# A change to a kernel

A Trainium2 kernel in Tile for eight cores. Each change is traced through the code before it is run; then its result is given, and at the end why.

## The inputs

From the reference program:

~~~python
D_MODEL = 1024
BATCH = 1
SEQ = 1024
DEPTH = 2
CTX_LEN = 256
GRID_W = 64
N_MIXERS = 2
N_ATTN_LAYERS = (DEPTH + 1) // 2
N_SSD_LAYERS = DEPTH // 2
EPS = 1e-6
ATTN_HEAD_DIM = 64
ATTN_HEADS = D_MODEL // ATTN_HEAD_DIM
ATTN_KV_HEADS = 4
ATTN_GROUP = ATTN_HEADS // ATTN_KV_HEADS
ATTN_WIDTH = ATTN_HEADS * ATTN_HEAD_DIM
ATTN_KV_WIDTH = ATTN_KV_HEADS * ATTN_HEAD_DIM
ATTN_IN = 2 * ATTN_WIDTH + 2 * ATTN_KV_WIDTH
WINDOW = 128
BLOCK = 128
ROPE_BASE = 10000.0
SSD_WIDTH = 2 * D_MODEL
SSD_HEAD_DIM = 64
SSD_HEADS = SSD_WIDTH // SSD_HEAD_DIM
SSD_GROUPS = 8
SSD_HEADS_PER_GROUP = SSD_HEADS // SSD_GROUPS
SSD_STATE = 128
SSD_CONV = 5
SSD_CHUNK = 128
SSD_CONV_DIM = SSD_WIDTH + 2 * SSD_GROUPS * SSD_STATE
SSD_IN = SSD_WIDTH + SSD_CONV_DIM + 2 * SSD_HEADS
kernel_name = "hybrid_swa_ssd_diffusion_prefix"
_drawn_inputs = setup_float32
def setup_float32(seed: int = 0) -> dict:
    key = jax.random.key(0)
    ks = jax.random.split(key, 20)
    f32 = jnp.float32
    nrm = lambda k, shape, s: jax.random.normal(k, shape, f32) * s
    dt0 = jnp.exp(jax.random.uniform(ks[12], (N_SSD_LAYERS, 2, SSD_HEADS), f32,
                                     math.log(1e-3), math.log(1e-1)))
    return {
        'x': nrm(ks[0], (BATCH, SEQ, D_MODEL), 1.0),
        'c': nrm(ks[1], (BATCH, D_MODEL), 1.0),
        'ctx': nrm(ks[2], (BATCH, CTX_LEN, D_MODEL), 1.0),
        'c_ctx': nrm(ks[3], (D_MODEL,), 1.0),
        'w_ada': nrm(ks[4], (DEPTH, D_MODEL, 3 * D_MODEL), 0.5 * D_MODEL ** -0.5),
        'b_ada': nrm(ks[5], (DEPTH, 3 * D_MODEL), 0.02),
        'attn_w_in': nrm(ks[6], (N_ATTN_LAYERS, D_MODEL, ATTN_IN), D_MODEL ** -0.5),
        'attn_sink': nrm(ks[7], (N_ATTN_LAYERS, ATTN_HEADS), 0.5),
        'attn_w_out': nrm(ks[8], (N_ATTN_LAYERS, ATTN_WIDTH, D_MODEL), ATTN_WIDTH ** -0.5),
        'ssd_w_in': nrm(ks[9], (N_SSD_LAYERS, D_MODEL, SSD_IN), D_MODEL ** -0.5),
        'ssd_conv_w': nrm(ks[10], (N_SSD_LAYERS, SSD_CONV, SSD_CONV_DIM), SSD_CONV ** -0.5),
        'ssd_conv_b': nrm(ks[11], (N_SSD_LAYERS, SSD_CONV_DIM), 0.02),
        'ssd_dt_bias': dt0 + jnp.log(-jnp.expm1(-dt0)),
        'ssd_a_log': jnp.log(jax.random.uniform(ks[13], (N_SSD_LAYERS, 2, SSD_HEADS), f32, 1.0, 16.0)),
        'ssd_d': 1.0 + nrm(ks[14], (N_SSD_LAYERS, SSD_HEADS), 0.1),
        'ssd_norm_w': 1.0 + nrm(ks[15], (N_SSD_LAYERS, SSD_WIDTH), 0.1),
        'ssd_w_out': nrm(ks[16], (N_SSD_LAYERS, SSD_WIDTH, D_MODEL), SSD_WIDTH ** -0.5),
        'final_norm_w': 1.0 + nrm(ks[17], (D_MODEL,), 0.1),
    }
def setup_float32(seed=0):
    import zlib
    import numpy as np
    out = dict(_drawn_inputs(seed))
    spreads = {}
    factors = {'ctx': 3.868, 'attn_sink': 8.0, 'ssd_conv_b': 6.717, 'ssd_d': 4.949}
    for name, (base, spread) in spreads.items():
        noise = np.random.default_rng([zlib.crc32(name.encode()), seed]).standard_normal(out[name].shape)
        drawn = base * np.exp(spread * noise) if base else spread * noise
        out[name] = __import__('jax').numpy.asarray(drawn.astype(out[name].dtype))
    for name, factor in factors.items():
        out[name] = (out[name] * factor).astype(out[name].dtype)
    return out
def setup_inputs():
    return {k: jnp.asarray(v).astype(jnp.bfloat16) for k, v in setup_float32(0).items()}
~~~

## The kernel

This version passes the check below.

~~~python
import math
import ml_dtypes
import numpy as np
import concourse.bass as bass
from concourse import mybir
AF = mybir.ActivationFunctionType
OP = mybir.AluOpType
AX = mybir.AxisListType
BF = mybir.dt.bfloat16
F32 = mybir.dt.float32
RG = [list(range(8))]
EPS = 1e-6
NEG = -1e30
P = 128
def input_shard_spec():
    return {
        "w_ada": (None, None, ("core_a", "core_b", "hbm")),
        "b_ada": (None, ("core_a", "core_b", "hbm")),
    }
def _consts():
    i = np.arange(P)
    row, col = i[:, None], i[None, :]
    ident = (row == col).astype(np.float32)
    low = np.where(row >= col, 0.0, NEG)
    upp = np.where(row <= col, 0.0, NEG)
    U = (row <= col).astype(np.float32)
    L = (row >= col).astype(np.float32)
    GT = (row > col).astype(np.float32)
    LT = (row < col).astype(np.float32)
    rot = np.zeros((P, P), np.float32)
    for m in range(P):
        b, d = m // 32, m % 32
        if d < 16:
            rot[b * 32 + d + 16, m] = -1.0
        else:
            rot[b * 32 + d - 16, m] = 1.0
    hiA = np.tile((col >= 64), (P, 1)).astype(np.float32)
    loB = np.tile((col < 64), (P, 1)).astype(np.float32)
    row0 = np.zeros((P, P), np.float32)
    row0[0, :] = 1.0
    rotk = rot.copy()
    rotk[64:, :] = 0
    rotk[:, 64:] = 0
    ones = np.ones((P, P), np.float32)
    names = ["ident", "low", "upp", "U", "L", "GT", "LT", "rot", "hiA", "loB", "row0", "rotk", "ones"]
    mats = [ident, low, upp, U, L, GT, LT, rot, hiA, loB, row0, rotk, ones]
    packed = np.concatenate(mats, axis=1).astype(ml_dtypes.bfloat16)
    idx = {n: k for k, n in enumerate(names)}
    pos = np.arange(1024)
    rowp, colp = pos // 64, pos % 64
    cs = np.zeros((P, 2, 1024), np.float32)
    inv = 10000.0 ** (-np.arange(0, 32, 2, dtype=np.float32) / 32)
    for p in range(P):
        d = p % 64
        ps = rowp if d < 32 else colp
        ang = ps.astype(np.float32) * inv[(d % 32) % 16]
        cs[p, 0] = np.cos(ang)
        cs[p, 1] = np.sin(ang)
    return packed, idx, cs.astype(ml_dtypes.bfloat16)
def kernel(tc, ins, outs):
    nc = tc.nc
    mm = nc.tensor.matmul
    LNEXP, SILU = "natural_log_exp_and_others", "silu_and_others"
    sync_dep = mybir.DependencyInfo(mybir.DependencyClass.Sync, mybir.DependencyReason.DATA)
    nosync = mybir.DependencyInfo(mybir.DependencyClass.NoSync, mybir.DependencyReason.DATA)
    tab = {"mark": None, "seen": []}
    def queue_after(after, before):
        tc.add_manual_dep(after, before.name, nosync, reason="issue order")
    def phase(name):
        i = nc.scalar.preload_act_table_set(name)
        i = getattr(i, "ins", i)
        for j in tab["seen"]:
            queue_after(i, j)
        if tab["mark"] is not None:
            queue_after(i, tab["mark"])
        tab["mark"], tab["seen"] = i, []
    def act(out, in_, func, **kw):
        i = nc.scalar.activation(out, in_, func, **kw)
        if func in (AF.Exp, AF.Ln, AF.Silu):
            if tab["mark"] is not None:
                queue_after(i.ins, tab["mark"])
            tab["seen"].append(i.ins)
        return i
    V = nc.vector
    G = nc.gpsimd
    out = outs[0]
    packed, CI, cs = _consts()
    cb_d = nc.inline_tensor(packed, name="cbf")
    cs_d = nc.inline_tensor(cs, name="csn")
    pid = nc.sync.partition_id()
    def ds(off, mul, n):
        return bass.ds(pid * mul + off, n)
    import contextlib
    with contextlib.ExitStack() as st:
        sb = st.enter_context(tc.sbuf_pool(name="sb", bufs=1))
        stl = contextlib.ExitStack()
        pl = stl.enter_context(tc.sbuf_pool(name="pl", bufs=1, side="right"))
        wk = stl.enter_context(tc.sbuf_pool(name="wk", bufs=2, side="right"))
        sta = contextlib.ExitStack()
        pa = sta.enter_context(tc.sbuf_pool(name="pa", bufs=1))
        wka = sta.enter_context(tc.sbuf_pool(name="wka", bufs=2))
        dma = nc.sync.dma_start
        dma2 = nc.scalar.dma_start
        crows = sb.tile([16, P], BF, name="crows")
        cbt = sb.tile([P, len(CI), P], BF, name="cbt")
        cbs = cb_d[:, :].rearrange("p (n f) -> p n f", f=P)
        idt = sb.tile([P, P], BF, name="idt")
        wada = [(pa if l == 0 else pl).tile([P, 9, 384], BF, name=f"wada{l}") for l in range(2)]
        dma(out=crows[0:8, :], in_=ins["c"][0, :].rearrange("(k p) -> k p", p=P))
        dma2(out=crows[8:16, :], in_=ins["c_ctx"][:].rearrange("(k p) -> k p", p=P))
        dma2(out=idt[:], in_=cbs[:, CI["ident"], :])
        for l in range(2):
            (V if l == 0 else G).memset(wada[l][:, 8, :], 0.0)
        dma(out=wada[0][:, 0:8, :], in_=ins["w_ada"][0].rearrange("(k p) c -> p k c", p=P))
        dma(out=wada[0][0:1, 8, :], in_=ins["b_ada"][0:1, :])
        ident = idt[:]
        xs_in = pa.tile([P, 10, 1024], BF, name="xs_in")
        dma(out=xs_in[:, 8:10, :], in_=ins["ctx"][0].rearrange("(t p) d -> p t d", p=P))
        cft = sb.tile([P, 4, P], F32, name="cft")
        C = lambda n: cbt[:, CI[n], :]
        identf, Uf, Lf, onesf = (cft[:, j, :] for j in range(4))
        win = pa.tile([P, 8, 3, P], BF, name="win")
        wi = ins["attn_w_in"][0].rearrange("(k p) c -> p k c", p=P)
        pid2 = pid >> 1
        dma(out=win[:, :, 0, :], in_=wi[:, :, ds(0, 128, 128)])
        dma(out=win[:, :, 1, 0:64], in_=wi[:, :, bass.ds(pid2 * 64 + 1024, 64)])
        dma(out=win[:, :, 1, 64:128], in_=wi[:, :, bass.ds(pid2 * 64 + 1280, 64)])
        gated = []
        def xload(t):
            gated.append(dma(out=xs_in[:, t : t + 2, :], in_=ins["x"][0, t * P : (t + 2) * P, :].rearrange("(t p) d -> p t d", p=P)))
        xload(0)
        gated.append(dma(out=win[:, :, 2, :], in_=wi[:, :, ds(1536, 128, 128)]))
        xload(2)
        xload(4)
        xload(6)
        gated.append(dma(out=cbt[:], in_=cbs))
        cst = pa.tile([P, 2, 1024], BF, name="cst")
        gated.append(dma(out=cst[:], in_=cs_d[:, :, :]))
        V.tensor_copy(identf, ident)
        sinkb = sb.tile([P, 2], BF, name="sinkb")
        dma(out=sinkb[:], in_=ins["attn_sink"][0, ds(0, 2, 2)].partition_broadcast(P))
        xo_l = pl.tile([P, 1024], BF, name="xo_l")
        xo_c = pl.tile([P, 1024], BF, name="xo_c")
        G.memset(xo_c[:], 0.0)
        dma(out=xo_l[:], in_=ins["x"][0, ds(0, 128, 128), :])
        dma(out=xo_c[0:32, :], in_=ins["ctx"][0, ds(0, 32, 32), :])
        dma(out=wada[1][0:1, 8, :], in_=ins["b_ada"][1:2, :])
        dma(out=wada[1][:, 0:8, :], in_=ins["w_ada"][1].rearrange("(k p) c -> p k c", p=P))
        wout = pl.tile([P, 8, 1024], BF, name="wout")
        dma(out=wout[:], in_=ins["attn_w_out"][0].rearrange("(k p) c -> p k c", p=P))
        sw = ins["ssd_w_in"][0].rearrange("(k p) c -> p k c", p=P)
        wzd = sb.tile([P, 8, 264], BF, name="wzd")
        dma(out=wzd[:, :, 0:256], in_=sw[:, :, ds(0, 256, 256)])
        for d in range(2):
            dma(out=wzd[:, :, 256 + 4 * d : 260 + 4 * d], in_=sw[:, :, ds(6144 + 32 * d, 4, 4)])
        wx = sb.tile([P, 8, 4, P], BF, name="wx")
        dma(out=wx[:, :, 0:2, :].rearrange("p k a b -> p k (a b)"), in_=sw[:, :, ds(2048, 256, 256)])
        dma(out=wx[:, :, 2, :], in_=sw[:, :, ds(4096, 128, 128)])
        dma(out=wx[:, :, 3, :], in_=sw[:, :, ds(5120, 128, 128)])
        crw = sb.tile([8, 512], BF, name="crw")
        V.memset(crw[:], 0.0)
        cw = ins["ssd_conv_w"][0]
        cbv = ins["ssd_conv_b"]
        for o, off, n, mul in ((0, 0, 256, 256), (256, 2048, 128, 128), (384, 3072, 128, 128)):
            dma(out=crw[0:5, o : o + n], in_=cw[:, ds(off, mul, n)])
            dma(out=crw[5:6, o : o + n], in_=cbv[:, ds(off, mul, n)])
        dma(out=crw[6:7, 0:256], in_=ins["ssd_norm_w"][:, ds(0, 256, 256)])
        dtb = sb.tile([P, 2, 4], BF, name="dtb")
        alog = sb.tile([P, 2, 4], BF, name="alog")
        dskip = sb.tile([P, 4], BF, name="dskip")
        for d in range(2):
            dma(out=dtb[:, d, :], in_=ins["ssd_dt_bias"][0, d, ds(0, 4, 4)].partition_broadcast(P))
            dma(out=alog[:, d, :], in_=ins["ssd_a_log"][0, d, ds(0, 4, 4)].partition_broadcast(P))
        dma(out=dskip[:], in_=ins["ssd_d"][0, ds(0, 4, 4)].partition_broadcast(P))
        fw = sb.tile([P, 1024], BF, name="fw")
        dma(out=fw[:], in_=ins["final_norm_w"][:].partition_broadcast(P))
        modT = [sb.tile([P, 24, 2], F32, name=f"modT{l}") for l in range(2)]
        sil = sb.tile([P, 2, 9], BF, name="sil")
        V.memset(sil[:], 1.0)
        epst = sb.tile([P, 1], F32, name="epst")
        V.memset(epst[:], EPS)
        def adaln(l, ps, tag="m_ps", bufs=1):
            m_ps = ps.tile([P, 3, 2], F32, name="m_ps", tag=tag, bufs=bufs)
            for j in range(3):
                for k in range(9):
                    mm(m_ps[:, j, :], lhsT=wada[l][:, k, j * P : (j + 1) * P], rhs=sil[:, :, k], start=(k == 0), stop=(k == 8))
            mine = sb.tile([P, 6], F32, name=f"mine{l}")
            ev = V.tensor_copy(mine[:], m_ps[:].rearrange("p j v -> p (j v)"))
            mg = modT[l][:].rearrange("p (r j) v -> p r (j v)", j=3)
            with tc.collective(replica_groups=RG, shared_outs=[mg], sems=1) as cc:
                (s,) = cc.sems
                cc.remote_dma_broadcast_einops(mg, mine[:], remote_sem=s, repeat="R p f -> S p R f")
                cc.wait_inc(s, 16, acquire=[mg])
            mo = V.tensor_scalar_add(modT[l][:, 8:16, :], modT[l][:, 8:16, :], 1.0)
            return ev, mo
        uT = pa.tile([P, 8, 1280], BF, name="uT")
        ss = sb.tile([P, 10], F32, name="ss")
        rst = sb.tile([P, 10], F32, name="rst")
        xTo = pl.tile([P, 8, 160], BF, name="xTo")
        gT = pl.tile([P, 8, 160], BF, name="gT")
        qa = pl.tile([P, 2, 1280], BF, name="qa")
        ka = pl.tile([P, 1282], BF, name="ka")
        G.memset(qa[64:128, :, :], 1.0)
        G.memset(ka[64:128, :], 0.0)
        G.memset(ka[0:64, 1280:1282], 0.0)
        vA = pl.tile([P, 10, 64], BF, name="vA")
        def project(g0, n, ps):
            pj = []
            for ct in range(3):
                p_ = ps.tile([P, 512], F32, name="pj", bufs=3)
                for k in range(8):
                    mm(p_[:, 0:n], lhsT=win[:, k, ct, :], rhs=uT[:, k, g0 : g0 + n], start=(k == 0), stop=(k == 7))
                pj.append(p_)
            lat = g0 < 1024
            raw = wka.tile([P, 2, 512], BF, name="raw")
            act(raw[:, 0, 0:n], pj[0][:, 0:n], AF.Copy)
            V.tensor_copy(raw[:, 1, 0:n], pj[1][:, 0:n])
            if lat:
                r0 = g0 // 128
                act(gT[:, r0 : r0 + 4, 0:128], pj[2][:].rearrange("p (r f) -> p r f", f=128), AF.Silu)
            else:
                act(gT[:, :, 128:160], pj[2][:, 0:256].rearrange("p (r f) -> p r f", f=32), AF.Copy)
            if lat:
                rp = ps.tile([P, 2, 512], F32, name="rp", bufs=1)
                mm(rp[:, 0, :], lhsT=C("rot"), rhs=raw[:, 0, :], start=True, stop=True)
                mm(rp[:, 1, :], lhsT=C("rotk"), rhs=raw[:, 1, :], start=True, stop=True)
                for i in (1, 0):
                    np_ = P if i == 0 else 64
                    t1 = wka.tile([P, 512], BF, name="t1")
                    t2 = wka.tile([P, 512], BF, name="t2")
                    G.tensor_tensor(t1[0:np_], raw[0:np_, i, :], cst[0:np_, 0, g0 : g0 + 512], OP.mult)
                    V.tensor_tensor(t2[0:np_], rp[0:np_, i, :], cst[0:np_, 1, g0 : g0 + 512], OP.mult)
                    if i == 0:
                        for h in range(2):
                            V.tensor_tensor(qa[0:64, h, g0 : g0 + n], t1[64 * h : 64 * h + 64], t2[64 * h : 64 * h + 64], OP.add)
                    else:
                        V.tensor_tensor(ka[0:64, g0 : g0 + n], t1[0:64], t2[0:64], OP.add)
            else:
                for h in range(2):
                    V.tensor_copy(qa[0:64, h, g0 : g0 + n], raw[64 * h : 64 * h + 64, 0, 0:n])
                V.tensor_copy(ka[0:64, g0 : g0 + n], raw[0:64, 1, 0:n])
            vt = ps.tile([P, 4, P], BF, name="vt", tag="m_ps", bufs=1)
            for t in range(n // 128):
                nc.tensor.transpose(vt[:, t, :], raw[:, 1, t * P : (t + 1) * P], ident)
            t0 = g0 // 128
            V.tensor_copy(vA[:, t0 : t0 + n // 128, :], vt[:, 0 : n // 128, 64:128])
        phase(SILU)
        cwT = sb.tile([P, 4, 8], F32, name="cwT")
        diag = sb.tile([P, 4, 5, P], BF, name="diag")
        dT = sb.tile([P, 2], F32, name="dT")
        diagD = sb.tile([P, 2, P], BF, name="diagD")
        Aneg = sb.tile([P, 8], F32, name="Aneg")
        gbc = sb.tile([P, 1024], F32, name="gbc")
        with tc.psum_pool(name="ps0", bufs=1) as ps0:
            c_ps = ps0.tile([P, 16], BF, name="c_ps", tag="m_ps", bufs=1)
            nc.tensor.transpose(c_ps[:], crows[:], ident[0:16, 0:16])
            act(sil[:, :, 0:8], c_ps[:].rearrange("p (v k) -> p v k", v=2), AF.Silu)
            phase(LNEXP)
            ev, mo = adaln(0, ps0)
            for dd in gated:
                tc.add_manual_dep(dd.ins, ev.ins.name, sync_dep, reason="after modulation send")
            def stats(g0, g1, behind=()):
                for t in range(g0, g1):
                    if t % 2 == 0:
                        scr = wka.tile([P, 1024], BF, name="scr", bufs=1)
                        i = act(scr[:], xs_in[:, t, :], AF.Square, accum_out=ss[:, t : t + 1])
                    else:
                        scr2 = wka.tile([P, 1024], BF, name="scr2", bufs=1)
                        i = V.scalar_tensor_tensor(scr2[:], xs_in[:, t, :], 1.0, xs_in[:, t, :], OP.mult, OP.mult, accum_out=ss[:, t : t + 1])
                    for b in behind:
                        if b.ins.engine == i.ins.engine:
                            queue_after(i.ins, b.ins)
                act(rst[:, g0:g1], ss[:, g0:g1], AF.Ln, scale=1.0 / 1024, bias=epst[:])
                act(rst[:, g0:g1], rst[:, g0:g1], AF.Exp, scale=-0.5)
            late = []
            def norm(g0, g1):
                ev = []
                for t in range(g0, g1):
                    if t % 2 == 0:
                        late[:] = [G.tensor_scalar(xs_in[:, t, :], xs_in[:, t, :], rst[:, t : t + 1], 1.0, OP.mult, OP.mult)]
                    else:
                        V.tensor_scalar_mul(xs_in[:, t, :], xs_in[:, t, :], rst[:, t : t + 1])
                n = (g1 - g0) * P
                v = 0 if g0 < 8 else 1
                for kk in range(0, 8, 2):
                    tp = ps0.tile([P, 2, 512], BF, name="tp", bufs=2)
                    for k in (kk, kk + 1):
                        for t in range(g0, g1):
                            nc.tensor.transpose(tp[:, k - kk, (t - g0) * P : (t - g0 + 1) * P], xs_in[:, t, k * P : (k + 1) * P], ident)
                    for k in (kk, kk + 1):
                        o = uT[:, k, g0 * P : g1 * P]
                        if k % 2 == 0:
                            ev.append(V.tensor_scalar(o, tp[:, 0, 0:n], modT[0][:, 8 + k, v : v + 1], modT[0][:, k, v : v + 1], OP.mult, OP.add))
                        else:
                            ev.append(act(o, tp[:, 1, 0:n], AF.Identity, scale=modT[0][:, 8 + k, v : v + 1], bias=modT[0][:, k, v : v + 1]))
                return ev
            stats(8, 10)
            ev = norm(8, 10)
            project(1024, 256, ps0)
            stats(0, 4, [mo] + ev)
            norm(0, 4)
            stats(4, 8)
            phase(SILU)
            act(gT[:, :, 128:160], gT[:, :, 128:160], AF.Silu)
            project(0, 512, ps0)
            norm(4, 8)
            for i in (
                G.tensor_scalar(ka[64:65, 1280:1282], sinkb[64:65, :], 8.0, 1.0, OP.mult, OP.mult),
                G.tensor_copy(Uf, C("U")),
                G.tensor_copy(Lf, C("L")),
                G.tensor_copy(onesf, C("ones")),
            ):
                queue_after(i.ins, late[0].ins)
            project(512, 512, ps0)
        phase(LNEXP)
        sta.close()
        stb = contextlib.ExitStack()
        pb = stb.enter_context(tc.sbuf_pool(name="pb", bufs=1, reuse_waits="tile"))
        act(Aneg[:], alog[:].rearrange("p a b -> p (a b)"), AF.Exp)
        G.tensor_scalar(Aneg[:], Aneg[:], -1.0, 1.0, OP.mult, OP.mult)
        oT = pl.tile([P, 8, 160], BF, name="oT")
        with tc.psum_pool(name="ps2", bufs=1) as ps2:
            units = [(b, h) for b in [8, 9] + list(range(8)) for h in range(2)]
            live = {}
            def keys(b):
                lo, hi = (max(0, b - 1), min(8, b + 2)) if b < 8 else (8, 8)
                return lo, hi, list(range(lo, hi)) + [8, 9]
            def scores(u):
                b, h = units[u]
                lo, hi, kts = keys(b)
                nl = (hi - lo) * P
                W = nl + 256
                bs = slice(b * P, (b + 1) * P)
                s1 = ps2.tile([P, 1024], F32, name="s1", tag="s1", bufs=2)
                cut = []
                for o, n, src in ((0, nl, lo * P), (nl, 256, 1024), (W, 1, 1280 + h)):
                    while n > 0:
                        m = min(512 - (o % 512), n)
                        cut.append((o, m, src))
                        o, src, n = o + m, src + m, n - m
                for a, m, src in cut:
                    masks = []
                    for kt in kts:
                        if b < 8 and kt < 8 and kt != b:
                            s0, s1_ = max(kt * P, src), min((kt + 1) * P, src + m)
                            if s0 < s1_:
                                masks.append((a + s0 - src, s1_ - s0, "upp" if kt < b else "low", s0 - kt * P))
                    mm(s1[:, a : a + m], lhsT=qa[:, h, bs], rhs=ka[:, src : src + m], start=True, stop=not masks)
                    for i, (ma, mn, nm, mo) in enumerate(masks):
                        mm(s1[:, ma : ma + mn], lhsT=ident, rhs=C(nm)[:, mo : mo + mn], start=False, stop=i == len(masks) - 1)
                st3 = wk.tile([P, 4], F32, name="st3", bufs=4)
                V.tensor_reduce(st3[:, 0:1], s1[:, 0 : W + 1], AX.X, OP.max)
                V.tensor_scalar_mul(st3[:, 1:2], st3[:, 0:1], -0.125)
                p_ = wk.tile([P, 641], BF, name="p_", bufs=3)
                act(p_[:, 0 : W + 1], s1[:, 0 : W + 1], AF.Exp, scale=0.125, bias=st3[:, 1:2], accum_out=st3[:, 2:3])
                V.reciprocal(st3[:, 3:4], st3[:, 2:3])
                live[u] = [p_, st3]
            def turn(u):
                b, h = units[u]
                nk = len(keys(b)[2])
                pp = ps2.tile([P, 5, P], BF, name="pp", tag="pp", bufs=2)
                for i in range(nk):
                    nc.tensor.transpose(pp[:, i, :], live[u][0][:, i * P : (i + 1) * P], ident)
                pT = wk.tile([P, 5, P], BF, name="pT", bufs=3)
                if u % 4 == 3:
                    V.tensor_copy(pT[:, 0:nk], pp[:, 0:nk])
                else:
                    act(pT[:, 0:nk], pp[:, 0:nk], AF.Copy)
                live[u].append(pT)
            def values(u):
                b, h = units[u]
                kts = keys(b)[2]
                _, st3, pT = live.pop(u)
                if h == 0:
                    live["os", b] = wk.tile([P, P], BF, name="os", bufs=2)
                os_ = live["os", b]
                po = ps2.tile([P, 64], F32, name="po", tag="o", bufs=2)
                for i, kt in enumerate(kts):
                    mm(po[:], lhsT=pT[:, i, :], rhs=vA[:, kt, :], start=(i == 0), stop=(i == len(kts) - 1))
                V.tensor_scalar_mul(os_[:, 64 * h : 64 * h + 64], po[:], st3[:, 3:4])
                if h == 1:
                    ot = ps2.tile([P, P], BF, name="ot", tag="o", bufs=2)
                    nc.tensor.transpose(ot[:], live.pop(("os", b))[:], ident)
                    if b < 8:
                        V.tensor_tensor(oT[:, b, 0:128], ot[:], gT[:, b, 0:128], OP.mult)
                    else:
                        rs = slice(4 * (b - 8), 4 * (b - 8) + 4)
                        V.tensor_tensor(oT[:, rs, 128:160], ot[:].rearrange("p (r f) -> p r f", f=32), gT[:, rs, 128:160], OP.mult)
            for u in range(len(units) + 2):
                if u < len(units):
                    scores(u)
                if 0 <= u - 1 < len(units):
                    turn(u - 1)
                if 0 <= u - 2 < len(units):
                    values(u - 2)
                if u == 6:
                    adaln(1, ps2, "o", 2)
                if u == 10:
                    for k in range(0, 8, 4):
                        xp_ = ps2.tile([P, 4, 160], BF, name="xp_", tag="o", bufs=2)
                        for i in range(4):
                            ks = slice((k + i) * P, (k + i + 1) * P)
                            nc.tensor.transpose(xp_[:, i, 0:128], xo_l[:, ks], ident)
                            nc.tensor.transpose(xp_[:, i, 128:160], xo_c[:, ks], ident[:, 0:32])
                        act(xTo[:, k : k + 4, :], xp_[:], AF.Copy)
        oR = pl.tile([P, 8, 160], BF, name="oR")
        with tc.collective(replica_groups=RG, shared_outs=[oR[:]], sems=1) as cc:
            (s,) = cc.sems
            cc.remote_dma_broadcast_einops(oR[:], oT[:], remote_sem=s, rearrange="R p S f -> S p R f")
            cc.wait_inc(s, 16, acquire=[oR[:]])
        hT = pl.tile([P, 8, 160], F32, name="hT")
        u1 = pl.tile([P, 8, 160], BF, name="u1")
        hres = sb.tile([P, 1024], F32, name="hres")
        with tc.psum_pool(name="ps3", bufs=2) as ps3:
            sq = pl.tile([P, 8, 160], BF, name="sq")
            mp = ps3.tile([P, 160], F32, name="mp", bufs=1)
            for c in range(8):
                yp = ps3.tile([P, 160], F32, name="yp")
                for k in range(8):
                    mm(yp[:], lhsT=wout[:, k, c * P : (c + 1) * P], rhs=oR[:, k, :], start=(k == 0), stop=(k == 7))
                V.scalar_tensor_tensor(hT[:, c, 0:128], yp[:, 0:128], modT[0][:, 16 + c, 0:1], xTo[:, c, 0:128], OP.mult, OP.add)
                V.scalar_tensor_tensor(hT[:, c, 128:160], yp[:, 128:160], modT[0][:, 16 + c, 1:2], xTo[:, c, 128:160], OP.mult, OP.add)
                if c % 2:
                    act(sq[:, c - 1 : c + 1], hT[:, c - 1 : c + 1], AF.Square)
            for c in range(8):
                mm(mp[:], lhsT=C("ones"), rhs=sq[:, c, :], start=(c == 0), stop=(c == 7))
            r1 = pl.tile([P, 160], F32, name="r1")
            act(r1[:], mp[:], AF.Ln, scale=1.0 / 1024, bias=epst[:])
            act(r1[:], r1[:], AF.Exp, scale=-0.5)
            ub = pl.tile([P, 8, 160], BF, name="ub")
            for c0 in (0, 4):
                V.tensor_tensor(ub[:, c0 : c0 + 4], hT[:, c0 : c0 + 4], r1[:].unsqueeze(1).to_broadcast([P, 4, 160]), OP.mult)
                for c in range(c0, c0 + 4):
                    sc, sh = modT[1][:, 8 + c, :], modT[1][:, c, :]
                    if c % 2:
                        act(u1[:, c, 0:128], ub[:, c, 0:128], AF.Identity, scale=sc[:, 0:1], bias=sh[:, 0:1])
                    else:
                        V.tensor_scalar(u1[:, c, 0:128], ub[:, c, 0:128], sc[:, 0:1], sh[:, 0:1], OP.mult, OP.add)
                    G.tensor_scalar(u1[:, c, 128:160], ub[:, c, 128:160], sc[:, 1:2], sh[:, 1:2], OP.mult, OP.add)
        Ug = pb.tile([P, 8, 8, 160], BF, name="Ug")
        with tc.collective(replica_groups=RG, shared_outs=[Ug[:]], sems=1) as cc:
            (s,) = cc.sems
            cc.remote_dma_broadcast_einops(Ug[:], u1[:], remote_sem=s, repeat="R p k f -> S p R k f")
            cc.wait_inc(s, 16, acquire=[Ug[:]])
        Uc = pb.tile([P, 8, 256], BF, name="Uc")
        for k in range(8):
            ucc = (V if k % 2 else G).tensor_copy(Uc[:, k, :].rearrange("p (r f) -> p r f", f=32), Ug[:, :, k, 128:160])
        with tc.psum_pool(name="ps4", bufs=2) as ps4:
            for c in range(0, 8, 4):
                hp = ps4.tile([P, 512], F32, name="hp")
                for i in range(4):
                    nc.tensor.transpose(hp[:, i * P : (i + 1) * P], hT[:, c + i, 0:128], identf)
                V.tensor_copy(hres[:, c * P : c * P + 512], hp[:])
            cwp = ps4.tile([P, 4, 8], BF, name="cwp", tag="g", bufs=2)
            for t in range(4):
                nc.tensor.transpose(cwp[:, t, :], crw[:, t * P : (t + 1) * P], ident[0:8, 0:8])
            V.tensor_copy(cwT[:], cwp[:])
            for t in range(4):
                for j in range(5):
                    (V if j % 2 else G).tensor_scalar(diag[:, t, j, :], ident, cwT[:, t, j : j + 1], 1.0, OP.mult, OP.mult)
            dk = dskip[:].rearrange("p (a b) -> p a b", b=2)
            G.tensor_copy(dT[0:64, :], dk[0:64, :, 0])
            G.tensor_copy(dT[64:128, :], dk[64:128, :, 1])
            for t in range(2):
                G.tensor_scalar(diagD[:, t, :], ident, dT[:, t : t + 1], 1.0, OP.mult, OP.mult)
            for c in range(0, 8, 4):
                gp = ps4.tile([P, 512], F32, name="gp", tag="g", bufs=2)
                for i in range(4):
                    mm(gp[:, i * P : (i + 1) * P], lhsT=modT[1][:, 16 + c + i, 0:1].to_broadcast([P, P]), rhs=identf, start=True, stop=True)
                act(gbc[:, c * P : c * P + 512], gp[:], AF.Copy)
        stl.close()
        pr = st.enter_context(tc.sbuf_pool(name="pr", bufs=1, side="right", reuse_waits="tile"))
        wk = st.enter_context(tc.sbuf_pool(name="wk2", bufs=2, side="right", reuse_waits="tile"))
        wo2 = pr.tile([P, 16, 1024], BF, name="wo2")
        wo2s = ins["ssd_w_out"][0].rearrange("(k p) c -> p k c", p=P)
        for q in range(4):
            w_ = dma(out=wo2[:, 4 * q : 4 * q + 4, :], in_=wo2s[:, 4 * q : 4 * q + 4, :])
            tc.add_manual_dep(w_.ins, ucc.ins.name, sync_dep, reason="after the all-gather")
        phase(SILU)
        zs = pb.tile([P, 8, 256], BF, name="zs")
        zT = pb.tile([P, 2, 1024], BF, name="zT")
        dtr = sb.tile([P, 10, 8], F32, name="dtr")
        xpad = pb.tile([P, 4, 1288], BF, name="xpad")
        G.memset(xpad[:, :, 0:2], 0.0)
        G.memset(xpad[:, :, 1026:1030], 0.0)
        G.memset(xpad[:, :, 1286:1288], 0.0)
        xT = pb.tile([P, 2, 1280], BF, name="xT")
        BT = pb.tile([P, 1280], BF, name="BT")
        CT = pb.tile([P, 1024], BF, name="CT")
        Bt = pb.tile([P, 10, P], BF, name="Bt")
        xz = pr.tile([P, 8, 2, 2, P], BF, name="xz")
        xw = pb.tile([P, 10, 2, 256], BF, name="xw")
        S = pr.tile([P, 2, 10, 256], BF, name="S")
        M = pb.tile([P, 8, 2, 4, P], BF, name="M")
        dtv = sb.tile([P, 10, 2, 4], F32, name="dtv")
        sd = sb.tile([P, 10, 2, 4], F32, name="sd")
        da = sb.tile([P, 2, 10, 4], F32, name="da")
        acs = sb.tile([P, 2, 10, 4], F32, name="acs")
        eac = sb.tile([P, 2, 10, 4], F32, name="eac")
        ela = sb.tile([P, 2, 10, 4], F32, name="ela")
        t_a = sb.tile([P, 10, 8], F32, name="t_a")
        yT = sb.tile([P, 8, 2, P], BF, name="yT")
        UL = cbt[:, CI["U"] : CI["U"] + 2, :]
        def prev(d, c):
            if d == 0:
                return 9 if c == 0 else c - 1
            return {7: 8, 8: 9}.get(c, c + 1)
        with tc.psum_pool(name="ps5", bufs=1) as ps5:
            def pa_(name):
                return ps5.tile([P, 512], F32, name=name, tag="a", bufs=3)
            for t in range(8):
                zp = pa_("zp")
                for k in range(8):
                    mm(zp[:, 0:264], lhsT=Ug[:, t, k, 0:128], rhs=wzd[:, k, :], start=(k == 0), stop=(k == 7))
                act(zs[:, t, :], zp[:, 0:256], AF.Silu)
                V.tensor_copy(dtr[:, t, :], zp[:, 256:264])
            for t in range(2):
                zp = pa_("zp")
                for k in range(8):
                    mm(zp[:, 0:8], lhsT=Uc[:, k, t * P : (t + 1) * P], rhs=wzd[:, k, 256:264], start=(k == 0), stop=(k == 7))
                V.tensor_copy(dtr[:, 8 + t, :], zp[:, 0:8])
            phase(LNEXP)
            V.tensor_tensor(dtr[:], dtr[:], dtb[:].rearrange("p a b -> p (a b)").unsqueeze(1).to_broadcast([P, 10, 8]), OP.add)
            V.scalar_tensor_tensor(t_a[:], dtr[:], -1.0, dtr[:], OP.mult, OP.min)
            act(t_a[:], t_a[:], AF.Exp)
            act(t_a[:], t_a[:], AF.Ln, bias=1.0)
            dfl = dtv[:].rearrange("p c d h -> p c (d h)")
            V.scalar_tensor_tensor(dfl, dtr[:], 0.0, t_a[:], OP.max, OP.add)
            V.tensor_tensor(da[:].rearrange("p d c h -> p c d h"), dtv[:], Aneg[:].rearrange("p (d h) -> p d h", d=2).unsqueeze(1).to_broadcast([P, 10, 2, 4]), OP.mult)
            ap_ = ps5.tile([P, 2, 2, 40], F32, name="ap_", tag="b", bufs=1)
            for d in range(2):
                dflat = da[:, d].rearrange("p c h -> p (c h)")
                mm(ap_[:, 0, d, :], lhsT=(Uf if d == 0 else Lf), rhs=dflat, start=True, stop=True)
                mm(ap_[:, 1, d, :], lhsT=onesf, rhs=dflat, start=True, stop=True)
            fl = lambda a: a[:].rearrange("p d c h -> p d (c h)")
            V.tensor_copy(fl(acs), ap_[:, 0])
            V.tensor_tensor(fl(acs), ap_[:, 1], fl(acs), OP.subtract)
            act(fl(ela), ap_[:, 1], AF.Exp)
            act(fl(eac), ap_[:, 0], AF.Exp)
            act(acs[:], acs[:], AF.Exp)
            V.tensor_tensor(sd[:], acs[:].rearrange("p d c h -> p c d h"), dtv[:], OP.mult)
            def proj(ct, groups):
                for g in groups:
                    xp2 = pa_("xp2")
                    for k in range(8):
                        if g < 2:
                            mm(xp2[:], lhsT=wx[:, k, ct, :], rhs=Ug[:, 4 * g : 4 * g + 4, k, 0:128], start=(k == 0), stop=(k == 7))
                        else:
                            mm(xp2[:, 0:256], lhsT=wx[:, k, ct, :], rhs=Uc[:, k, :], start=(k == 0), stop=(k == 7))
                    o, n = (2 + 512 * g, 512) if g < 2 else (1030, 256)
                    if g % 2:
                        V.tensor_copy(xpad[:, ct, o : o + n], xp2[:, 0:n])
                    else:
                        act(xpad[:, ct, o : o + n], xp2[:, 0:n], AF.Copy)
            def conv(ct, g, dst):
                i, n = (512 * g, 512) if g < 2 else (1028, 256)
                cp = pa_("cp")
                for j in range(5):
                    mm(cp[:, 0:n], lhsT=diag[:, ct, j, :], rhs=xpad[:, ct, i + j : i + j + n], start=(j == 0), stop=(j == 4))
                act(dst, cp[:, 0:n], AF.Silu, bias=cwT[:, ct, 5:6])
            def tr_tile():
                return ps5.tile([P, 1024], BF, name="tr", tag="tr", bufs=2)
            def chain(d, c):
                E_ = G if d == 0 else V
                hd = wk.tile([P, 256], BF, name=f"hd{d}", bufs=1)
                E_.tensor_tensor(hd[:].rearrange("p (h j) -> p h j", h=4), S[:, d, prev(d, c), :].rearrange("p (h j) -> p h j", h=4), ela[:, d, c, :].unsqueeze(2).to_broadcast([P, 4, 64]), OP.mult)
                E_.tensor_tensor(S[:, d, c, :], S[:, d, c, :], hd[:], OP.add)
            proj(2, (2, 0, 1))
            for c in range(8):
                V.tensor_tensor(M[:, c], UL.unsqueeze(2).to_broadcast([P, 2, 4, P]), da[:, :, c, :].unsqueeze(3).to_broadcast([P, 2, 4, P]), OP.mult)
                ep = ps5.tile([P, 512], F32, name="ep", tag=("b", "st", "yo")[c % 3], bufs=1)
                for d in range(2):
                    mm(ep[:], lhsT=C("GT" if d == 0 else "LT"), rhs=M[:, c, d].rearrange("p h f -> p (h f)"), start=(d == 0), stop=(d == 1))
                act(M[:, c, 0].rearrange("p h f -> p (h f)"), ep[:], AF.Exp)
            proj(0, (2, 0, 1))
            phase(SILU)
            for hh in range(2):
                G.memset(xz[:, :, :, hh, 64 - 64 * hh : 128 - 64 * hh], 0.0)
            for c in range(8):
                E_ = G if c >= 5 else V
                wt = wk.tile([P, 2, 4, P], BF, name="wtg" if c >= 5 else "wt", bufs=1)
                E_.tensor_tensor(wt[:], UL.unsqueeze(2).to_broadcast([P, 2, 4, P]), dtv[:, c].unsqueeze(3).to_broadcast([P, 2, 4, P]), OP.mult)
                E_.tensor_tensor(M[:, c, 1], wt[:, 0], wt[:, 1], OP.add)
                E_.tensor_tensor(M[:, c, 0], M[:, c, 0], M[:, c, 1], OP.mult)
            for gz in range(2):
                trz = tr_tile()
                for ct in range(2):
                    for t in range(4):
                        nc.tensor.transpose(trz[:, (ct * 4 + t) * P : (ct * 4 + t + 1) * P], zs[:, 4 * gz + t, ct * P : (ct + 1) * P], ident)
                act(zT[:, :, 512 * gz : 512 * gz + 512], trz[:].rearrange("p (a b) -> p a b", a=2), AF.Copy)
            for g in (2, 0, 1):
                lo, n = 512 * g, (512 if g < 2 else 256)
                conv(2, g, BT[:, lo : lo + n])
                tr = tr_tile()
                for t in range(n // P):
                    nc.tensor.transpose(tr[:, t * P : (t + 1) * P], BT[:, lo + t * P : lo + (t + 1) * P], ident)
                act(Bt[:, lo // P : (lo + n) // P, :].rearrange("p a b -> p (a b)"), tr[:, 0:n], AF.Copy)
            proj(1, (2, 0, 1))
            for g in (2, 0, 1):
                lo, n = 512 * g, (512 if g < 2 else 256)
                for ct in range(2):
                    conv(ct, g, xT[:, ct, lo : lo + n])
                tr = tr_tile()
                nt = n // P
                c0 = lo // P
                for t in range(nt):
                    for ct in range(2):
                        nc.tensor.transpose(tr[:, t * 256 + ct * P : t * 256 + (ct + 1) * P], xT[:, ct, (c0 + t) * P : (c0 + t + 1) * P], ident)
                xk = wk.tile([P, 4, 256], BF, name="xk", bufs=2)
                act(xk[:, 0:nt].rearrange("p t f -> p (t f)"), tr[:, 0 : 2 * n], AF.Copy)
                if g < 2:
                    x5 = xk[:].rearrange("p t (a b j) -> p t a b j", a=2, b=2)
                    for hh in range(2):
                        G.tensor_copy(xz[:, c0 : c0 + 4, :, hh, 64 * hh : 64 * hh + 64], x5[:, :, :, hh, :])
                chunks = list(range(c0, c0 + nt))
                if g == 1:
                    chunks.reverse()
                for c in chunks:
                    V.tensor_tensor(xw[:, c].rearrange("p d (h j) -> p d h j", h=4), xk[:, c - c0].rearrange("p (h j) -> p h j", h=4).unsqueeze(1).to_broadcast([P, 2, 4, 64]), sd[:, c].unsqueeze(3).to_broadcast([P, 2, 4, 64]), OP.mult)
                    st_ = ps5.tile([P, 2, 256], F32, name="st_", tag=("st", "b")[c % 2], bufs=1)
                    mm(st_[:].rearrange("p d f -> p (d f)"), lhsT=Bt[:, c, :], rhs=xw[:, c].rearrange("p d f -> p (d f)"), start=True, stop=True)
                    act(S[:, :, c, :], st_[:], AF.Copy)
                    if g == 2 and c == 9:
                        chain(0, 9)
                        chain(1, 8)
                    elif g == 0:
                        chain(0, c)
                    elif g == 1:
                        chain(1, c)
                if g == 0:
                    proj(3, (0, 1))
            for c in range(4, 7):
                chain(0, c)
            for c in range(3, 0, -1):
                chain(1, c)
            for g in range(2):
                conv(3, g, CT[:, 512 * g : 512 * g + 512])
            phase(LNEXP)
            for g in range(2):
                cbp = ps5.tile([P, 4, P], F32, name="cbp", tag=("b", "yo")[g], bufs=1)
                for t in range(4):
                    cs_ = slice((4 * g + t) * P, (4 * g + t + 1) * P)
                    mm(cbp[:, t, :], lhsT=BT[:, cs_], rhs=CT[:, cs_], start=True, stop=True)
                cbm = wk.tile([P, 4, P], BF, name="cbm", bufs=2)
                act(cbm[:], cbp[:], AF.Copy)
                for t in (0, 2):
                    c = 4 * g + t
                    V.tensor_tensor(M[:, c : c + 2, 1], M[:, c : c + 2, 0], cbm[:, t : t + 2, :].unsqueeze(2).to_broadcast([P, 2, 4, P]), OP.mult)
            for c0 in (4, 2, 6, 0):
                yp = ps5.tile([P, 2, 2, P], F32, name="yp", tag="a", bufs=3)
                for ct in range(2):
                    mm(yp[:, ct], lhsT=diagD[:, ct, :], rhs=xT[:, ct, c0 * P : (c0 + 2) * P], start=(ct == 0), stop=False)
                for ci in range(2):
                    for ct in range(2):
                        for hh in range(2):
                            mm(yp[:, ct, ci, :], lhsT=xz[:, c0 + ci, ct, hh, :], rhs=M[:, c0 + ci, 1, 2 * ct + hh, :], start=False, stop=False)
                for ci in range(2):
                    c = c0 + ci
                    yo = ps5.tile([P, 2, 256], F32, name="yo", tag=("yo", "b")[ci], bufs=1)
                    for d in range(2):
                        mm(yo[:, d], lhsT=CT[:, c * P : (c + 1) * P], rhs=S[:, d, prev(d, c), :], start=True, stop=True)
                    tt = wk.tile([P, 2, 256], BF, name="tt", bufs=2)
                    V.tensor_tensor(tt[:].rearrange("p d (h j) -> p d h j", h=4), yo[:].rearrange("p d (h j) -> p d h j", h=4), eac[:, :, c, :].unsqueeze(3).to_broadcast([P, 2, 4, 64]), OP.mult)
                    for d in range(2):
                        for ct in range(2):
                            mm(yp[:, ct, ci, :], lhsT=tt[:, d, ct * P : (ct + 1) * P], rhs=ident, start=False, stop=(ci == 1 and d == 1 and ct == 1))
                ug = wk.tile([P, 2, 2, P], BF, name="ug", bufs=2)
                V.tensor_tensor(ug[:].rearrange("p a c f -> p a (c f)"), yp[:].rearrange("p a c f -> p a (c f)"), zT[:, :, c0 * P : (c0 + 2) * P], OP.mult)
                sq2 = wk.tile([P, 2, 2, P], BF, name="sq2", bufs=1)
                act(sq2[:], ug[:], AF.Square, scale=1.0 / 16)
                mp2 = ps5.tile([P, 256], F32, name="mp2", tag="st", bufs=1)
                for ct in range(2):
                    mm(mp2[:], lhsT=C("ones"), rhs=sq2[:, ct].rearrange("p c f -> p (c f)"), start=(ct == 0), stop=(ct == 1))
                rr2 = wk.tile([P, 2, P], BF, name="rr2")
                rf_ = rr2[:].rearrange("p c f -> p (c f)")
                act(rf_, mp2[:], AF.Ln, bias=epst[:])
                act(rf_, rf_, AF.Exp, scale=-0.5)
                for ct in range(2):
                    V.scalar_tensor_tensor(yT[:, c0 : c0 + 2, ct, :], ug[:, ct], cwT[:, ct, 6:7], rr2[:], OP.mult, OP.mult)
        stb.close()
        pc = st.enter_context(tc.sbuf_pool(name="pc", bufs=1, reuse_waits="tile"))
        yR = sb.tile([P, 8, 2, P], BF, name="yR")
        with tc.collective(replica_groups=RG, shared_outs=[yR[:]], sems=1) as cc:
            (s,) = cc.sems
            cc.remote_dma_broadcast_einops(yR[:].rearrange("p r a b -> p r (a b)"), yT[:].rearrange("p r a b -> p r (a b)"), remote_sem=s, rearrange="R p S f -> S p R f")
            cc.wait_inc(s, 16, acquire=[yR[:]])
        h2 = pc.tile([P, 1024], F32, name="h2")
        s4 = sb.tile([P, 2], F32, name="s4")
        fin = pc.tile([P, 1024], BF, name="fin")
        with tc.psum_pool(name="ps8", bufs=1) as ps8:
            for hf in range(2):
                fs = slice(512 * hf, 512 * hf + 512)
                fp = ps8.tile([P, 512], F32, name="fp", bufs=2)
                for k in range(16):
                    mm(fp[:], lhsT=yR[:, k // 2, k % 2, :], rhs=wo2[:, k, fs], start=(k == 0), stop=(k == 15))
                V.tensor_tensor(h2[:, fs], fp[:], gbc[:, fs], OP.mult)
                V.tensor_tensor(h2[:, fs], h2[:, fs], hres[:, fs], OP.add)
                scr4 = wk.tile([P, 512], BF, name="scr4", bufs=1)
                act(scr4[:], h2[:, fs], AF.Square, accum_out=s4[:, hf : hf + 1])
            rf = sb.tile([P, 1], F32, name="rf")
            V.tensor_tensor(rf[:], s4[:, 0:1], s4[:, 1:2], OP.add)
            act(rf[:], rf[:], AF.Ln, scale=1.0 / 1024, bias=epst[:])
            act(rf[:], rf[:], AF.Exp, scale=-0.5)
            V.scalar_tensor_tensor(fin[:], h2[:], rf[:], fw[:], OP.mult, OP.mult)
        fall = pc.tile([P, 8, 1024], BF, name="fall")
        with tc.collective(replica_groups=RG, shared_outs=[fall[:]], sems=1) as cc:
            (s,) = cc.sems
            cc.remote_dma_broadcast_einops(fall[:], fin[:], remote_sem=s, repeat="R p f -> S p R f")
            cc.wait_inc(s, 16, acquire=[fall[:]])
        dma(out=out[0].rearrange("(r p) f -> p r f", p=P), in_=fall[:])
~~~

## The check

Each version is built for the chip and then run in the instruction-level simulator with its race detector on. The run must end, and the outputs must be finite and agree with the reference within bounds. A version can fail by a data race, a semaphore race, a deadlock, NaN or inf, wrong values, a read of memory that it has not written, or a refusal by the build. The simulator fills memory that was never written with NaN and refuses most reads of bytes that still belong to an earlier tile. Tile gives a tile its slot at its first write; tiles of one tag take their slots in the order in which the code first writes them, while other ready work may be reordered; a deadlock over slots is found when the kernel is built. The race detector takes semaphore waits and drains, with what follows from them, as order. Queue order serves between TensorE's matmuls and transposes, except in the row-tile case below; on another engine it does not order a compute instruction's write after an earlier compute instruction's read, whatever the distance. It also counts as data races, when nothing orders them, two engines on one PSUM bank and 32-partition quadrant, reads included; two matmuls from different row tiles of one tiling mode into one bank and quadrant; and two Pool instructions in which different Q7 cores both read or both write the same 16 partitions, the cores being counted from each operand's start partition. A wait on an engine's compute instruction covers its earlier compute instructions. Most reads of SBUF or PSUM bytes last written under another tensor's name are refused, padding included.

## Change 1, to the kernel above

~~~diff
--- before.py
+++ after.py
@@ -3,6 +3,7 @@
 import numpy as np
 import concourse.bass as bass
 from concourse import mybir
+from concourse.libnrt import PhysicalAddress, get_dma_mask_from_physical, logical_to_physical_core_id
 AF = mybir.ActivationFunctionType
 OP = mybir.AluOpType
 AX = mybir.AxisListType
@@ -164,7 +165,9 @@
         for o, off, n, mul in ((0, 0, 256, 256), (256, 2048, 128, 128), (384, 3072, 128, 128)):
             dma(out=crw[0:5, o : o + n], in_=cw[:, ds(off, mul, n)])
             dma(out=crw[5:6, o : o + n], in_=cbv[:, ds(off, mul, n)])
-        dma(out=crw[6:7, 0:256], in_=ins["ssd_norm_w"][:, ds(0, 256, 256)])
+        nrw = sb.tile([16, P], BF, name="nrw")
+        dma(out=nrw[:], in_=ins["ssd_norm_w"][0].rearrange("(k p) -> k p", p=P))
+        nwT = sb.tile([P, 16], F32, name="nwT")
         dtb = sb.tile([P, 2, 4], BF, name="dtb")
         alog = sb.tile([P, 2, 4], BF, name="alog")
         dskip = sb.tile([P, 4], BF, name="dskip")
@@ -353,7 +356,6 @@
                 V.tensor_scalar_mul(st3[:, 1:2], st3[:, 0:1], -0.125)
                 p_ = wk.tile([P, 641], BF, name="p_", bufs=3)
                 act(p_[:, 0 : W + 1], s1[:, 0 : W + 1], AF.Exp, scale=0.125, bias=st3[:, 1:2], accum_out=st3[:, 2:3])
-                V.reciprocal(st3[:, 3:4], st3[:, 2:3])
                 live[u] = [p_, st3]
             def turn(u):
                 b, h = units[u]
@@ -377,6 +379,7 @@
                 po = ps2.tile([P, 64], F32, name="po", tag="o", bufs=2)
                 for i, kt in enumerate(kts):
                     mm(po[:], lhsT=pT[:, i, :], rhs=vA[:, kt, :], start=(i == 0), stop=(i == len(kts) - 1))
+                V.reciprocal(st3[:, 3:4], st3[:, 2:3])
                 V.tensor_scalar_mul(os_[:, 64 * h : 64 * h + 64], po[:], st3[:, 3:4])
                 if h == 1:
                     ot = ps2.tile([P, P], BF, name="ot", tag="o", bufs=2)
@@ -455,6 +458,9 @@
             for t in range(4):
                 nc.tensor.transpose(cwp[:, t, :], crw[:, t * P : (t + 1) * P], ident[0:8, 0:8])
             V.tensor_copy(cwT[:], cwp[:])
+            nwp = ps4.tile([P, 16], BF, name="nwp", tag="g", bufs=2)
+            nc.tensor.transpose(nwp[:], nrw[:], ident[0:16, 0:16])
+            V.tensor_copy(nwT[:], nwp[:])
             for t in range(4):
                 for j in range(5):
                     (V if j % 2 else G).tensor_scalar(diag[:, t, j, :], ident, cwT[:, t, j : j + 1], 1.0, OP.mult, OP.mult)
@@ -675,8 +681,12 @@
                 rf_ = rr2[:].rearrange("p c f -> p (c f)")
                 act(rf_, mp2[:], AF.Ln, bias=epst[:])
                 act(rf_, rf_, AF.Exp, scale=-0.5)
-                for ct in range(2):
-                    V.scalar_tensor_tensor(yT[:, c0 : c0 + 2, ct, :], ug[:, ct], cwT[:, ct, 6:7], rr2[:], OP.mult, OP.mult)
+                V.tensor_tensor(yT[:, c0 : c0 + 2].rearrange("p c a f -> p a c f"), ug[:], rr2[:].unsqueeze(1).to_broadcast([P, 2, 2, P]), OP.mult)
+            for k in range(16):
+                G.tensor_scalar(wo2[:, k, :], wo2[:, k, :], nwT[:, k : k + 1], 1.0, OP.mult, OP.mult)
+            warm = ps5.tile([P, 512], F32, name="warm", tag="b", bufs=1)
+            for i in range(10):
+                mm(warm[:], lhsT=ident, rhs=sq2[:].rearrange("p a c f -> p (a c f)"), start=True, stop=True)
         stb.close()
         pc = st.enter_context(tc.sbuf_pool(name="pc", bufs=1, reuse_waits="tile"))
         yR = sb.tile([P, 8, 2, P], BF, name="yR")
@@ -685,26 +695,38 @@
             cc.remote_dma_broadcast_einops(yR[:].rearrange("p r a b -> p r (a b)"), yT[:].rearrange("p r a b -> p r (a b)"), remote_sem=s, rearrange="R p S f -> S p R f")
             cc.wait_inc(s, 16, acquire=[yR[:]])
         h2 = pc.tile([P, 1024], F32, name="h2")
-        s4 = sb.tile([P, 2], F32, name="s4")
+        s4 = sb.tile([P, 4], F32, name="s4")
         fin = pc.tile([P, 1024], BF, name="fin")
         with tc.psum_pool(name="ps8", bufs=1) as ps8:
-            for hf in range(2):
-                fs = slice(512 * hf, 512 * hf + 512)
-                fp = ps8.tile([P, 512], F32, name="fp", bufs=2)
+            for hf in range(4):
+                fs = slice(256 * hf, 256 * hf + 256)
+                fp = ps8.tile([P, 512], F32, name="fp", bufs=4)
                 for k in range(16):
-                    mm(fp[:], lhsT=yR[:, k // 2, k % 2, :], rhs=wo2[:, k, fs], start=(k == 0), stop=(k == 15))
-                V.tensor_tensor(h2[:, fs], fp[:], gbc[:, fs], OP.mult)
+                    mm(fp[:, 0:256], lhsT=yR[:, k // 2, k % 2, :], rhs=wo2[:, k, fs], start=(k == 0), stop=(k == 15))
+                V.tensor_tensor(h2[:, fs], fp[:, 0:256], gbc[:, fs], OP.mult)
                 V.tensor_tensor(h2[:, fs], h2[:, fs], hres[:, fs], OP.add)
-                scr4 = wk.tile([P, 512], BF, name="scr4", bufs=1)
+                scr4 = wk.tile([P, 256], BF, name="scr4", bufs=1)
                 act(scr4[:], h2[:, fs], AF.Square, accum_out=s4[:, hf : hf + 1])
+                G.tensor_tensor(h2[:, fs], h2[:, fs], fw[:, fs], OP.mult)
             rf = sb.tile([P, 1], F32, name="rf")
-            V.tensor_tensor(rf[:], s4[:, 0:1], s4[:, 1:2], OP.add)
+            V.tensor_reduce(rf[:], s4[:], AX.X, OP.add)
             act(rf[:], rf[:], AF.Ln, scale=1.0 / 1024, bias=epst[:])
             act(rf[:], rf[:], AF.Exp, scale=-0.5)
-            V.scalar_tensor_tensor(fin[:], h2[:], rf[:], fw[:], OP.mult, OP.mult)
-        fall = pc.tile([P, 8, 1024], BF, name="fall")
+            V.tensor_scalar_mul(fin[:, 0:576], h2[:, 0:576], rf[:])
+            act(fin[:, 576:1024], h2[:, 576:1024], AF.Copy, scale=rf[:])
+        fall = pc.tile([P, 7, 1024], BF, name="fall")
         with tc.collective(replica_groups=RG, shared_outs=[fall[:]], sems=1) as cc:
             (s,) = cc.sems
-            cc.remote_dma_broadcast_einops(fall[:], fin[:], remote_sem=s, repeat="R p f -> S p R f")
-            cc.wait_inc(s, 16, acquire=[fall[:]])
-        dma(out=out[0].rearrange("(r p) f -> p r f", p=P), in_=fall[:])
+            for arm in tc.SwitchCoreId([mybir.EngineType.Pool]):
+                rank = arm.logical % 8
+                base = arm.logical - rank
+                phys = [logical_to_physical_core_id(base + r, arm.node_id_4) for r in range(8)]
+                masks = [get_dma_mask_from_physical(phys[r], phys[0]) for r in range(8)]
+                if rank == 0:
+                    cc.wait_entry_barrier(synchronizes=[fall[:]])
+                    cc.wait_inc(s, sum(bin(m).count("1") for m in masks[1:]), acquire=[fall[:]])
+                else:
+                    to = PhysicalAddress.from_phys(phys[0], node_id=arm.node_id_4)
+                    cc.remote_dma(fall[:, rank - 1, :], fin[:], remote_sem=s, pid=to.pnc, routing_id=to.rid, dma_engine_mask=masks[rank])
+        dma(out=out[0, 0:P, :], in_=fin[:])
+        dma(out=out[0, P:1024, :].rearrange("(r p) f -> p r f", p=P), in_=fall[:])
~~~

### Trace

1. The hunks, in order.
 - An import of physical-address helpers.
 - `crw[6:7]` is no longer loaded. `nrw` [16,128] BF and `nwT` [128,16] F32 are added to `sb`.
 - `V.reciprocal` on `st3` moves from `scores` to `values`.
 - `nwp`, tag "g" of `ps4`, transposes `nrw` and is copied to `nwT`.
 - `yT` is written by one `tensor_tensor` without the norm weight. Sixteen Pool multiplies scale `wo2`, and ten `warm` matmuls use tag "b" of `ps5`.
 - The final projection runs in quarters: `fp` bufs=4, `s4` [P,4], `scr4` [P,256], and a Pool multiply of `h2` by `fw`.
 - `fin` is written by VectorE (0:576) and ScalarE (576:1024).
 - `fall` shrinks to seven rows and is filled by `cc.remote_dma` inside `tc.SwitchCoreId`. Two output DMAs follow.

2. Norm weight. Is the folded index the same weight? Before, core r multiplied channel 256r + 128ct + p by `cwT[:, ct, 6:7]`, loaded at offset 256r. Now `nrw` row k holds weights 128k to 128k+127, and the transpose puts weight 128k + p at `nwT[p, k]`. The projection pairs `yR[:, k // 2, k % 2, :]` with `wo2[:, k, fs]`. Row k=0 is rank 0, ct 0; k=7 is rank 3, ct 1, channel 896 + p = 256·3 + 128 + p; k=15 is rank 7, ct 1, channel 1920 + p. The weights agree. The weight commutes with the contraction, since `rr2` comes from `ug` before any weight. Only bf16 rounding moves.

3. Does any reader of `crw` row 6 see unwritten bytes? `V.memset(crw[:], 0.0)` covers all 8 rows and 512 columns, so the row is zero. The one use of `cwT[:, ct, 6:7]` is deleted. Row 5, the conv bias, is still loaded.

4. `nwp`: BF [128,16] in PSUM from `nrw[:]` and `ident[0:16, 0:16]`, 16 partitions on both operands, even count and unit step, so the paired 2-byte transpose write that the Trainium skill describes for PSUM lands each element in its place. In tag "g" the order is cwp, nwp, gp, gp over two slots; each earlier tile is consumed by a copy. `ps4` still needs hp 2 + g 2 = 4 banks. The `sb` growth is about 0.3 KiB, so no space sum is needed.

5. The reciprocal. `st3` has four slots. In trip u, `scores(u)` takes a slot while u-1 and u-2 are live, so three are needed. For u=2, `values(0)` reads `st3[:, 2:3]`, which unit 0's Exp wrote through `accum_out`, and writes column 3 before the multiply reads it. The last trip, u=21, runs `values(19)` on a live slot. No reader of column 3 exists earlier.

6. `yT`. Out is `yT[:, c0:c0+2]` as [P, c, a, f] permuted to [P, a, c, f] = [128,2,2,128]; `ug` has that shape. `rr2` [128,2,128] is unsqueezed and broadcast over a. For c0=4 it writes chunks 4 and 5, and for c0=0 chunks 0 and 1; the four trips cover 0 to 7. All operands start at partition 0 and lie in SBUF.

7. The `wo2` scaling. Does Pool see loaded bytes? The four loads cover k 0:4, 4:8, 8:12, 12:16; Pool reads and writes the same slice in place, which Tile tracks as RAW, and the later matmuls depend on it. Both operands start at partition 0, so each Q7 core keeps to its own 16 partitions. `nwT` is F32 and SBUF-resident, so no PSUM operand reaches Pool.

8. `warm`: [128,512] F32 is one bank in tag "b", after the ci=1 `yo` of c0=0, read by VectorE into `tt`. `sq2` is the last trip's tile, 2·2·128 = 512 columns, written by Square. Ten start=True matmuls overwrite one bank on one engine, and TensorE writes land in order. Nobody reads the result.

9. Quarters. hf=0 uses columns 0:256 and hf=3 uses 768:1024. Four `fp` tiles are four banks of eight. The sum of squares is taken by ScalarE before Pool's `h2` multiply; Tile orders that WAR on `h2`. `V.tensor_reduce` adds four columns, all written. `rf` then scales `h2`·`fw`, equal to the old expression. `fin` columns 0:576 and 576:1024 fill all 1024. A scale as a [128,1] pointer operand is one that the Trainium skill's ScalarE page provides; whether the builder takes it with Copy is not shown by the printed lines.

10. The last exchange on rank 0. Senders 1 to 7 write `fall[:, rank - 1, :]`, slots 0 to 6, each [128,1024] BF, matching `fin`. Rank 0 waits for the sum of set mask bits of ranks 1 to 7. Does that count fit? Each sender uses `dma_engine_mask=masks[rank]`, the same list with the same phys[0], so each bit is one completion increment if the remote semaphore counts participating engines. The older broadcasts waited 16 for eight sources, 2 each, which suggests 14 here. The total is reached only when all have landed, so the acquire is sound.

11. Readiness on rank 0. Could a sender write `fall` while rank 0 still uses the bytes for `Ug`? Rank 0 has `cc.wait_entry_barrier(synchronizes=[fall[:]])`; the other arms have only `cc.remote_dma`. How the collective makes senders wait for that barrier is left out, so no fault is drawn from it.

12. The output on rank 0. `dma(out=out[0, 0:P, :], in_=fin[:])` gives rows 0:128, and slot r-1 maps to rows 128r onward by `"(r p) f -> p r f"`, 896 = 7·128 rows. This is right for rank 0.

13. The output on ranks 1 to 7. Who writes `fall` there? The two final DMAs stand outside the `for arm in tc.SwitchCoreId(...)` loop, so each core issues `dma(out=out[0, P:1024, :]..., in_=fall[:])`. On rank 3, for example, the arm sends `fin` to `phys[0]` only; the slice `fall[:, rank - 1, :]` names the destination on core 0. No arm sends to cores 1 to 7, and nothing local writes `fall`. Before the change the broadcast filled `fall` on every core.

14. What lies in those bytes? `pc` opens after `stb.close()` frees `pb`, on the same side. Its sizes are h2 4096, fin 2048 and fall 7·2048 = 14336, in all 20480 bytes per partition; `Ug`, the first tile of `pb`, is 8·8·160·2 = 20480 bytes. If `pc` takes the start of the freed region, `fall` lies wholly inside the old `Ug`, last written under that name. At any other place it would lie over another `pb` tile or never-written bytes. Does the collective's `shared_outs=[fall[:]]` write anything? It declares a destination; it moves no bytes on cores 1 to 7.

15. Could the read be harmless because only rank 0's `out` counts? That may save a comparison of values, but the check refuses the read itself. No predicate on rank surrounds the DMA.

16. Weighing. Arithmetic, slots and banks close. The read of `fall` on ranks 1 to 7 happens on every schedule, and comes before any comparison of outputs. Wrong values on those cores would be the second form of the same fault. What remains uncertain is whether cores other than 0 are held to the rule, and how the builder handles the arms. The forecast is a refused read of another tile's bytes.

Verdict before the run: it reads memory that it has not written, or goes out of bounds (chance of passing: 30 in 100).

### Result

The version read memory that it had not written, or went out of bounds.

~~~text
concourse.bass_interp.WorkerFailure: Worker process crashed during simulation: 2 (exit code 1), 4 (exit code 1), 6 (exit code 1), 7 (exit code 1), 8 (exit code 1)
Worker 2 raised RuntimeError: Attempt to read data for sbuf tensor fall_2270 (id: 228) accessed memory that's potentially conflicting with
- Ug_1293 (line 443, id: 147)
(The other workers' errors are in this exception's `raised`, and on stderr.)
~~~

## Trying a fix

Step 13 found it and step 14 placed it: worker 2 refuses the final read of `fall_2270`, whose bytes still belong to `Ug_1293`. A repair can confine that read to the receiving core. The rank 0 arm is the place, since its `cc.wait_inc` already covers `fall`.

~~~diff
--- before.py
+++ after.py
@@ -726,7 +726,7 @@
                     cc.wait_entry_barrier(synchronizes=[fall[:]])
                     cc.wait_inc(s, sum(bin(m).count("1") for m in masks[1:]), acquire=[fall[:]])
+                    G.dma_start(out=out[0, P:1024, :].rearrange("(r p) f -> p r f", p=P), in_=fall[:])
                 else:
                     to = PhysicalAddress.from_phys(phys[0], node_id=arm.node_id_4)
                     cc.remote_dma(fall[:, rank - 1, :], fin[:], remote_sem=s, pid=to.pnc, routing_id=to.rid, dma_engine_mask=masks[rank])
         dma(out=out[0, 0:P, :], in_=fin[:])
-        dma(out=out[0, P:1024, :].rearrange("(r p) f -> p r f", p=P), in_=fall[:])
~~~

Only rank 0 now reads `fall`, and a dependent inside its arm waits for the count announced there, so no core reads the old `Ug` bytes. The DMA moves to the Pool queue because the arms run on Pool. Two risks remain: the builder may not take an ordinary DMA inside the collective, and rows 128 to 1023 of `out` stay unwritten on ranks 1 to 7, which fails if those outputs are compared. Chance of passing: 57 in 100.

The patched version passed the check.

The run confirms that an ordinary DMA is accepted inside the rank 0 arm and that the check passes with rows 128 to 1023 unwritten on the other cores; it was not run on a chip. The patch cures the fault by removing their stale read, and gives up the Sync queue for this store. It does not restore the full output that every core held before the change: on ranks 1 to 7 the `out[0, 0:P, :]` store still puts the core's own `fin` where rank 0's rows belong, and the check passes. Moving that store into the rank 0 arm as well was not tried.

## Why change 1 failed

The rule that decides the case is the check's own: most reads of bytes last written under another tensor's name are refused, on any core, and this DMA's read of its source is one of them. Before the change the broadcast filled the buffer on every core, so the unconditional store was safe. On a chip the stale read is in bounds and would only fill rows 128 onward of the other cores' `out`, so likely only the checker objects (chip not run).

The trace in hindsight. The forecast was right, and step 13 decided it; step 14's sizes recount correctly. Step 10's guessed total of 14 rests on the older 2 per sender; the code sums mask bits, whose total no printed line shows. The patched version keeps that sum and passes. Step 11 rested on left-out lines about the entry barrier, and step 9 left Copy with a pointer scale open; the patched version keeps both and passes, which settles them for this check. Step 15's doubt is answered as far as this check goes: in the patched version ranks 1 to 7 leave rows 128 to 1023 of their `out` unwritten, and it passes.

To carry over. When an all-core broadcast becomes a send to one core, check every later read of the receive buffer that still runs on a core which no longer receives, and under which tensor name its bytes were last written there, if at all.
